# A change to a kernel

A Trainium2 kernel in Tile. Each change is traced through the code before it is run; then its result is given, and at the end why.

## The inputs

From the reference program:

~~~python
D_MODEL = 2048
BATCH = 1
SEQ = 256
DEPTH = 1
DEC_BATCH = 8
DEC_SEQ = 8
PAST_LEN = 1024
PAGE_SIZE = 128
A_HEADS = 8
A_DK = 128
A_DV = 128
A_WIDTH = A_HEADS * A_DV
A_CHUNK = 64
B_HEADS = 8
Q_RANK = 512
KV_RANK = 512
NOPE_DIM = 128
ROPE_DIM = 64
V_DIM = 128
B_WIDTH = B_HEADS * V_DIM
ROPE_THETA = 10000.0
MLA_SCALE = (NOPE_DIM + ROPE_DIM) ** -0.5
Q_BLOCK = 128
D_FF = 4 * D_MODEL
EPS = 1e-6
IN_SIZES = (A_HEADS * A_DK, A_HEADS * A_DK, A_HEADS * A_DV, A_WIDTH, Q_RANK, KV_RANK, ROPE_DIM, D_MODEL, D_MODEL)
IN_COLS = 3 * A_HEADS * A_DK + A_WIDTH + Q_RANK + KV_RANK + ROPE_DIM + 2 * D_MODEL
kernel_name = "hgrn2_mla_gated_hybrid_step"
~~~

The reference program's inputs, by name, type and shape:

~~~text
x_prompt: float32 [1, 256, 2048]
x_sample: float32 [8, 8, 2048]
c_prompt: float32 [1, 2048]
c_sample: float32 [8, 2048]
cache_ckv: float32 [1, 80, 128, 512]
cache_kpe: float32 [1, 80, 128, 64]
state_hgrn: float32 [1, 8, 8, 128, 128]
page_table: int32 [8, 8]
w_ada: float32 [1, 2048, 12288]
b_ada: float32 [1, 12288]
g_pre_mix: float32 [1, 2048]
g_post_mix: float32 [1, 2048]
g_pre_mlp: float32 [1, 2048]
g_post_mlp: float32 [1, 2048]
w_in: float32 [1, 2048, 9280]
lb_logits: float32 [2, 1024]
g_hgrn_norm: float32 [1, 1024]
w_a_out: float32 [1, 1024, 2048]
g_q_norm: float32 [1, 512]
w_q_up: float32 [1, 512, 1536]
g_kv_norm: float32 [1, 512]
w_kv_up: float32 [1, 512, 2048]
w_b_out: float32 [1, 1024, 2048]
w_o: float32 [1, 2048, 2048]
w_up: float32 [1, 2048, 8192]
w_down: float32 [1, 8192, 2048]
~~~

## The kernel

This version passes the check below. Parts that the changes do not touch are left out, as marked.

~~~python
from contextlib import ExitStack
import concourse.bass as bass
import concourse.tile as tile
from concourse import mybir
from concourse._compat import with_exitstack
F32 = mybir.dt.float32
F32R = mybir.dt.float32r
I32 = mybir.dt.int32
U8 = mybir.dt.uint8
AF = mybir.ActivationFunctionType
ALU = mybir.AluOpType
AX = mybir.AxisListType
PSUM = bass.MemoryType.PSUM
DRAM = bass.MemoryType.DRAM
D = 2048
NP = 256
NB = 8
NT = 8
NS = NB * NT
N = NP + NS
P = 128
KF = D // P
NH = 8
DK = 128
RANK = 512
RF = RANK // P
ROPE = 64
DFF = 4 * D
EPS = 1e-6
SCALE = (128 + ROPE) ** -0.5
PAST = 1024
LEVELS = (32, 16, 8, 4, 2, 1)
C_ONES, C_ROT, C_FOLD = 0, 128, 256
C_COS, C_SIN, C_SCAN, C_CAUS = 320, 640, 960, 1280
C_NEW, C_VM, C_PEXP, C_PR, C_E9, C_END = 1408, 1920, 1924, 2052, 2053, 2062
def _consts():
# ... lines 37 to 48 left out
    pos = np.concatenate([np.arange(NP), np.tile(PAST + np.arange(NT), NB)]).astype(np.float32)
    ang = (pos[None, :] * inv[:, None]).astype(np.float32).astype(np.float64)
    c[:, C_COS:C_COS + N] = np.tile(np.cos(ang), (4, 1))
    c[:, C_SIN:C_SIN + N] = np.tile(np.sin(ang), (4, 1))
# ... lines 53 to 72 left out
    return c, masks, np.eye(P, dtype=np.float32)
# ... lines 74 to 83 left out
):
    nc = tc.nc
    dbg = dbg or {}
    def dump(name, ap):
        if name in dbg:
            nc.sync.dma_start(out=dbg[name], in_=ap)
    w_ada, w_in, w_a_out, w_q_up = w_ada[0], w_in[0], w_a_out[0], w_q_up[0]
    w_kv_up, w_b_out, w_o, w_up, w_down = w_kv_up[0], w_b_out[0], w_o[0], w_up[0], w_down[0]
    const = ctx.enter_context(tc.tile_pool(name="const", bufs=1))
    wraw = ctx.enter_context(tc.tile_pool(name="wraw", bufs=3))
    whl = ctx.enter_context(tc.tile_pool(name="whl", bufs=3))
    adap = ctx.enter_context(tc.tile_pool(name="adap", bufs=1))
    acc = ctx.enter_context(tc.tile_pool(name="acc", bufs=4, space=PSUM))
    aux = ctx.enter_context(tc.tile_pool(name="aux", bufs=4, space=PSUM))
    dram = ctx.enter_context(tc.tile_pool(name="dram", bufs=1, space=DRAM))
    cst = const.tile([P, C_END], F32, name="cst")
    ident = const.tile([P, P], F32, name="ident")
    lmask = const.tile([P, len(LEVELS), P], U8, name="lmask")
# ... lines 102 to 106 left out
    def bank(pool=None):
        if pool is acc:
            return acc.tile([P, 512], F32, name="acc")
        return aux.tile([P, 512], F32, name="aux")
    def log_exp_tables(after):
        with tc.issue_after(after.ins):
            nc.scalar.preload_act_table_set("natural_log_exp_and_others")
    def mm(out, lhsT, rhs, start, stop):
        nc.tensor.matmul(out, lhsT=lhsT, rhs=rhs, start=start, stop=stop)
    def transpose(out, in_, k):
        nc.tensor.transpose(out=out, in_=in_, identity=ident[:k, :k])
    def mul(out, a, b, eng=None):
        (eng or nc.vector).tensor_tensor(out=out, in0=a, in1=b, op=ALU.mult)
    def add(out, a, b, eng=None):
        (eng or nc.vector).tensor_tensor(out=out, in0=a, in1=b, op=ALU.add)
    def sub(out, a, b, eng=None):
        (eng or nc.vector).tensor_tensor(out=out, in0=a, in1=b, op=ALU.subtract)
    def split(hi, lo, src):
        nc.scalar.copy(out=hi, in_=src)
        sub(lo, src, hi.bitcast(F32))
    def bc(ap, shape):
        return ap.broadcast_to(shape)
    def load_w(w2d, k0, nk, c0, ncols):
        raw = wraw.tile([P, 2048], F32, name="raw")
        rv = raw[:, 0:nk * ncols].rearrange("p (k c) -> p k c", c=ncols)
        nc.sync.dma_start(
            out=rv, in_=w2d[k0 * P:(k0 + nk) * P, c0:c0 + ncols].rearrange("(k p) c -> p k c", p=P))
        return raw, rv
    def split_w(rv, k0, nk, ncols):
        hi = whl.tile([P, 1024], F32R, name="whi")
        lo = whl.tile([P, 1024], F32R, name="wlo")
        hv = hi[:, 0:nk * ncols].rearrange("p (k c) -> p k c", c=ncols)
        lv = lo[:, 0:nk * ncols].rearrange("p (k c) -> p k c", c=ncols)
        split(hv, lv, rv[:, k0:k0 + nk])
        return hv, lv
    def mm3(out, wh, wl, xh, xl, start, stop):
        mm(out, wh, xh, start, False)
        mm(out, wh, xl, False, False)
        mm(out, wl, xh, False, stop)
    side = {"work": None, "per": 0}
    def advance(n):
        for _ in range(n):
            if side["work"] is not None and next(side["work"], 1) == 1:
                side["work"] = None
    def finish_side():
        while side["work"] is not None:
            advance(1)
    hook = {"every": 0, "n": 0}
    def tick():
        if hook["every"]:
            hook["n"] += 1
            if hook["n"] % hook["every"] == 0:
                next(ada_steps, None)
        advance(side["per"])
    def gemm(w2d, kt0, nkt, c0, xh, xl):
        ps = [bank(acc), bank(acc)]
        for r0 in range(0, nkt, 8):
            raw, rv = load_w(w2d, kt0 + r0, 8, c0, 256)
            for s in range(2):
                hv, lv = split_w(rv, 4 * s, 4, 256)
                for k in range(4):
                    kk = r0 + 4 * s + k
                    for m in range(2):
                        ms = slice(m * P, (m + 1) * P)
                        mm3(ps[m][:, 0:N], hv[:, k, ms], lv[:, k, ms], xh[:, kk], xl[:, kk],
                            kk == 0, kk == nkt - 1)
            tick()
        return ps
    def rstd_of(x, tmp, r):
        nc.scalar.activation(out=tmp, in_=x, func=AF.Ln)
        nc.scalar.activation(out=r, in_=tmp, func=AF.Exp, scale=-0.5)
        mul(tmp, r, r)
        mul(tmp, tmp, x)
        nc.vector.tensor_scalar(out=tmp, in0=tmp, scalar1=-0.5, scalar2=1.5, op0=ALU.mult, op1=ALU.add)
        mul(r, r, tmp)
    def mean_eps(out, ps, n):
        nc.vector.tensor_scalar(out=out, in0=ps, scalar1=1.0 / n, scalar2=EPS, op0=ALU.mult, op1=ALU.add)
    mod = const.tile([P, 96, 9], F32, name="mod")
    vec = const.tile([P, 192], F32, name="vec")
    lbv = const.tile([P, 3, 8], F32, name="lbv")
    cT = const.tile([P, KF, 32], F32, name="cT")
    pidx = const.tile([P, NB], I32, name="pidx")
    V_GPM, V_GPO, V_GPL, V_GPD, V_LB, V_GH, V_GQ, V_GKV, V_BA = 0, 16, 32, 48, 64, 80, 88, 92, 96
    def pool(name, bufs=1, side="left"):
        return tc.tile_pool(name=name, bufs=bufs, side=side, reuse_waits="tile")
    pstack = ExitStack()
    ppool = pstack.enter_context(pool("ppool", 1, "right"))
    part = ppool.tile([P, 4, 2, N], F32, name="part")
    init = ExitStack()
    ip = init.enter_context(tc.tile_pool(name="init", bufs=1, side="right", reuse_waits="tile"))
    ca = ip.tile([P, 2, P], F32, name="ca")
    nc.sync.dma_start(out=ca[:, 0], in_=c_sample.rearrange("b (f c) -> (b f) c", c=P))
    nc.sync.dma_start(out=ca[0:KF, 1], in_=c_prompt.rearrange("o (f c) -> (o f) c", c=P))
    nc.sync.dma_start(out=ident, in_=eye)
    sc_ = ip.tile([P, 2, P], F32, name="sc_")
    nc.vector.memset(cT, 0.0)
    ps = bank()
    for i, n in ((0, P), (1, KF)):
        nc.scalar.activation(out=sc_[0:n, i], in_=ca[0:n, i], func=AF.Sigmoid)
        mul(sc_[0:n, i], sc_[0:n, i], ca[0:n, i])
        transpose(ps[:, i * P:i * P + n], sc_[0:n, i], n)
    nc.vector.tensor_copy(out=cT[:, :, 0:1], in_=ps[:, P:P + KF].rearrange("p (f o) -> p f o", o=1))
    nc.vector.tensor_copy(out=cT[:, :, 1:9], in_=ps[:, 0:P].rearrange("p (b f) -> p f b", f=KF))
    def vcol(base, f):
        return vec[:, base + f:base + f + 1]
    def ada_gen():
        for cc in (4, 0, 5, 1, 6, 2, 7, 3) + tuple(range(8, 24)):
            ps = bank()
            for r0 in range(0, KF, 4):
                raw, rv = load_w(w_ada, r0, 4, cc * 512, 512)
                for k in range(4):
                    mm(ps[32 * k:32 * (k + 1)], cT[:, r0 + k], rv[:, k], r0 == 0, r0 == KF - 4)
                if r0 == KF - 4:
                    row = adap.tile([P, 512], F32, name="adarow")
                    nc.scalar.copy(out=row, in_=ps)
                    p2 = bank()
                    for j in range(4):
                        mm(p2[:, j * 9:(j + 1) * 9], row[:, j * P:(j + 1) * P], cst[:, C_E9:C_E9 + 9], True, True)
                    add(mod[:, 4 * cc:4 * cc + 4], p2[:, 0:36].rearrange("p (j c) -> p j c", c=9),
                        bc(vec[:, V_BA + 4 * cc:V_BA + 4 * cc + 4, None], [P, 4, 9]))
                yield
    ada_steps = ada_gen()
    for _ in range(3):
        next(ada_steps)
    nc.scalar.dma_start(out=cst, in_=consts)
    vrow = ip.tile([96, P], F32, name="vrow")
    brow = ip.tile([96, P], F32, name="brow")
    for src, r0, n in ((g_pre_mix, V_GPM, 16), (g_post_mix, V_GPO, 16), (g_pre_mlp, V_GPL, 16),
                       (g_post_mlp, V_GPD, 16), (lb_logits, V_LB, 16), (g_hgrn_norm, V_GH, 8),
                       (g_q_norm, V_GQ, 4), (g_kv_norm, V_GKV, 4)):
        nc.scalar.dma_start(out=vrow[r0:r0 + n], in_=src.rearrange("o (r c) -> (o r) c", c=P))
    nc.scalar.dma_start(out=brow, in_=b_ada.rearrange("o (r c) -> (o r) c", c=P))
    ptab = ip.tile([8, NB], I32, name="ptab")
    nc.scalar.dma_start(out=ptab, in_=page_table.rearrange("b g -> g b"))
    ps = bank()
    transpose(ps[:, 0:96], vrow, 96)
    transpose(ps[:, 96:192], brow, 96)
    nc.scalar.copy(out=vec, in_=ps[:, 0:192])
    def late_init():
        mraw = ip.tile([P, len(LEVELS), P], F32, name="mraw")
        nc.scalar.dma_start(out=mraw, in_=masks)
        nc.vector.tensor_copy(out=lmask, in_=mraw)
        l0, l1 = vec[:, V_LB:V_LB + 8], vec[:, V_LB + 8:V_LB + 16]
        lm = ip.tile([P, 3, 8], F32, name="lm")
        nc.vector.tensor_tensor(out=lm[:, 2], in0=l0, in1=l1, op=ALU.max)
        sub(lm[:, 0], l0, lm[:, 2])
        sub(lm[:, 1], l1, lm[:, 2])
        nc.scalar.activation(out=lm[:, 0:2], in_=lm[:, 0:2], func=AF.Exp)
        add(lm[:, 2], lm[:, 0], lm[:, 1])
        nc.vector.reciprocal(out=lm[:, 2], in_=lm[:, 2])
        mul(lbv[:, 0], lm[:, 0], lm[:, 2])
        nc.vector.tensor_scalar(out=lbv[:, 1], in0=lbv[:, 0], scalar1=-1.0, scalar2=1.0, op0=ALU.mult, op1=ALU.add)
        ptf = ip.tile([8, NB], F32, name="ptf")
        nc.vector.tensor_copy(out=ptf, in_=ptab)
        ps = bank()
        mm(ps[:, 0:NB], cst[0:8, C_PEXP:C_PEXP + P], ptf, True, True)
        pif = ip.tile([P, NB], F32, name="pif")
        nc.vector.tensor_scalar(out=pif, in0=ps[:, 0:NB], scalar1=16.0, scalar2=cst[:, C_PR:C_PR + 1],
                                op0=ALU.mult, op1=ALU.add)
        nc.vector.tensor_copy(out=pidx, in_=pif)
    def mod_gain(m0, g0, plus_one, f0=0, nf=KF):
        v = mod[:, m0 + f0:m0 + f0 + nf]
        if plus_one:
            nc.vector.tensor_scalar(out=v, in0=v, scalar1=1.0, scalar2=None, op0=ALU.add)
        mul(v, v, bc(vec[:, g0 + f0:g0 + f0 + nf, None], [P, nf, 9]))
    def smp(t):
        return t[:, :, NP:N].rearrange("p f (b t) -> p f b t", t=NT)
    def mods(m0, f0, nf):
        return bc(mod[:, m0 + f0:m0 + f0 + nf, 1:9, None], [P, nf, NB, NT])
    SH1, SC1, GT1, SH2, SC2, GT2 = 0, 16, 32, 48, 64, 80
    oA = dram.tile([P, NH, N], F32, name="oA")
    oB = dram.tile([P, NH, N], F32, name="oB")
    hstack = ExitStack()
    hpool = hstack.enter_context(pool("hpool"))
    hh = hpool.tile([P, KF, N], F32R, name="hh")
    hl = hpool.tile([P, KF, N], F32R, name="hl")
    kstack = ExitStack()
    keep = kstack.enter_context(pool("keep"))
    ckvT = keep.tile([P, RF, N], F32, name="ckvT")
    kpeT = keep.tile([P, N], F32, name="kpeT")
    ckvs = keep.tile([NS, RANK], F32, name="ckvs")
    xsm = x_sample.rearrange("b t d -> (b t) d")
    TOK = ((0, 0, P), (1, P, P), (2, NP, NS))
    qst_stack = ExitStack()
    mq = qst_stack.enter_context(pool("mq"))
    qst = mq.tile([P, 6, NB, NS], F32, name="qst")
    lrstack = ExitStack()
    lr = lrstack.enter_context(pool("lr"))
    kvd = ckvT
    qn = lr.tile([P, RF, N], F32, name="qn")
    qd = qn
    kr = lr.tile([P, N], F32, name="kr")
    def partial(q, cols, outs):
        raw = wraw.tile([P, 2048], F32, name="raw")
        rv = raw.rearrange("p (k c) -> p k c", c=512)
        rows = w_in[q * 512:(q + 1) * 512]
        if cols[1] == cols[0] + 256:
            nc.sync.dma_start(out=rv, in_=rows[:, cols[0]:cols[0] + 512].rearrange("(k p) c -> p k c", p=P))
        else:
            for i, c0 in enumerate(cols):
                nc.sync.dma_start(out=rv[:, :, 256 * i:256 * (i + 1)],
                                  in_=rows[:, c0:c0 + 256].rearrange("(k p) c -> p k c", p=P))
        ps = [bank(acc) for _ in range(4)]
        for s in range(2):
            hv, lv = split_w(rv, 2 * s, 2, 512)
            for k in range(2):
                kk = 4 * q + 2 * s + k
                for m in range(4):
                    ms = slice(m * P, (m + 1) * P)
                    mm3(ps[m][:, 0:N], hv[:, k, ms], lv[:, k, ms], hh[:, kk], hl[:, kk],
                        kk % 4 == 0, kk % 4 == 3)
        for m in range(4):
            if q == 0:
                nc.scalar.copy(out=outs[m], in_=ps[m][:, 0:N])
            else:
                add(outs[m], outs[m], ps[m][:, 0:N])
    def partial_kpe(q):
        raw, rv = load_w(w_in, 4 * q, 4, 5120, 64)
        hi = whl.tile([P, 1024], F32R, name="whi")
        lo = whl.tile([P, 1024], F32R, name="wlo")
        hv = hi[:, 0:512].rearrange("p (k o c) -> p k o c", o=2, c=64)
        lv = lo[:, 0:512].rearrange("p (k o c) -> p k o c", o=2, c=64)
        split(hv, lv, bc(rv[:, :, None, :], [P, 4, 2, 64]))
        ps = bank(acc)
        for k in range(4):
            ks = slice(k * P, (k + 1) * P)
            mm3(ps[:, 0:N], hi[:, ks], lo[:, ks], hh[:, 4 * q + k], hl[:, 4 * q + k], k == 0, k == 3)
        if q == 0:
            nc.scalar.copy(out=kr, in_=ps[:, 0:N])
        else:
            add(kr, kr, ps[:, 0:N])
    def steps(q, n):
        if q < 3:
            for _ in range(n):
                next(ada_steps)
    with pool("xp") as xp:
        hraw = xp.tile([P, KF, N], F32, name="hraw")
        xt = [xp.tile([P, D], F32, name=f"xt{i}") for i in range(3)]
        junk = xp.tile([P, D], F32, name="junk")
        ssq = xp.tile([P, 3], F32, name="ssq")
        rr = xp.tile([P, 3], F32, name="rr")
        tt = xp.tile([P, 3], F32, name="tt")
        for i, t0, n in TOK:
            nc.sync.dma_start(out=xt[i][0:n], in_=x_prompt[0, t0:t0 + n] if i < 2 else xsm)
            if i == 0:
                next(ada_steps)
        nc.vector.memset(ssq, 1.0)
        for i, t0, n in TOK:
            sq_ = nc.scalar.activation(out=junk[0:n], in_=xt[i][0:n], func=AF.Square, accum_out=ssq[0:n, i:i + 1])
        log_exp_tables(sq_)
        mean_eps(ssq, ssq, D)
        rstd_of(ssq, tt, rr)
        for i, t0, n in TOK:
            nc.vector.tensor_scalar(out=xt[i][0:n], in0=xt[i][0:n], scalar1=rr[0:n, i:i + 1], scalar2=None,
                                    op0=ALU.mult)
        for f in range(KF):
            ps = bank()
            fs = slice(f * P, (f + 1) * P)
            for i, t0, n in TOK:
                transpose(ps[:, t0:t0 + n], xt[i][0:n, fs], n)
            nc.scalar.copy(out=hraw[:, f], in_=ps[:, 0:N])
            if f % 4 == 3:
                next(ada_steps)
        late_init()
        for q in range(4):
            f0 = 4 * q
            mod_gain(SC1, V_GPM, True, f0, 4)
            hs = hraw[:, f0:f0 + 4]
            mul(smp(hs), smp(hs), mods(SC1, f0, 4), nc.gpsimd)
            add(smp(hs), smp(hs), mods(SH1, f0, 4), nc.gpsimd)
            for f in range(f0, f0 + 4):
                nc.vector.tensor_scalar(out=hraw[:, f, 0:NP], in0=hraw[:, f, 0:NP], scalar1=mod[:, SC1 + f, 0:1],
                                        scalar2=mod[:, SH1 + f, 0:1], op0=ALU.mult, op1=ALU.add)
            split(hh[:, f0:f0 + 4], hl[:, f0:f0 + 4], hs)
            partial(q, (4608, 4864), [kvd[:, f] for f in range(4)])
            steps(q, 2)
            partial(q, (4096, 4352), [qd[:, f] for f in range(4)])
            steps(q, 2)
            partial_kpe(q)
            partial(q, (0, 1024), [part[:, 0, 0], part[:, 0, 1], part[:, 1, 0], part[:, 1, 1]])
            steps(q, 2)
            partial(q, (2048, 3072), [part[:, 2, 0], part[:, 2, 1], part[:, 3, 0], part[:, 3, 1]])
            steps(q, 2)
        dump("h", hraw)
    init.close()
    with pool("lr2", 2) as lr2:
        for t, g0, dst in ((kvd, V_GKV, ckvT), (qd, V_GQ, qn)):
            sq = lr2.tile([P, RF, N], F32, name="lrsq")
            mul(sq, t, t)
            ps = bank()
            for f in range(RF):
                mm(ps[:, 0:N], ones, sq[:, f], f == 0, f == RF - 1)
            xx = lr2.tile([P, N], F32, name="lrx")
            tm = lr2.tile([P, N], F32, name="lrm")
            r = lr2.tile([P, N], F32, name="lrr")
            mean_eps(xx, ps[:, 0:N], RANK)
            rstd_of(xx, tm, r)
            for f in range(RF):
                nc.vector.scalar_tensor_tensor(out=dst[:, f], in0=t[:, f], scalar=vcol(g0, f), in1=r,
                                               op0=ALU.mult, op1=ALU.mult)
        ps = bank()
        mm(ps[:, 0:N], rot, kr, True, True)
        k2 = lr2.tile([P, N], F32, name="k2")
        mul(k2, ps[:, 0:N], sin)
        mul(kpeT, kr, cos)
        add(kpeT, kpeT, k2)
        for i, t0, n in TOK:
            ps = bank()
            for f in range(RF):
                transpose(ps[0:n, f * P:(f + 1) * P], ckvT[:, f, t0:t0 + n], P)
            if i < 2:
                ct = lr2.tile([P, RANK], F32, name="ctok")
                nc.scalar.copy(out=ct, in_=ps)
                nc.scalar.dma_start(out=ckv_p[0, 0, t0:t0 + n], in_=ct)
            else:
                nc.scalar.copy(out=ckvs, in_=ps[0:NS])
                nc.scalar.dma_start(out=ckv_s[0].rearrange("b t c -> (b t) c"), in_=ckvs)
        ps = bank()
        for i, t0, n in TOK:
            transpose(ps[0:n, i * 64:(i + 1) * 64], kpeT[0:64, t0:t0 + n], 64)
        kt = lr2.tile([P, 3, 64], F32, name="ktok")
        nc.scalar.copy(out=kt[:, 0:2], in_=ps[:, 0:128].rearrange("p (i c) -> p i c", c=64))
        nc.scalar.copy(out=kt[0:NS, 2], in_=ps[0:NS, 128:192])
# ... lines 430 to 434 left out
    with pool("mp") as mp, pool("mp2", 2) as mp2:
        qh = mp.tile([P, RF, N], F32R, name="qh")
        ql = mp.tile([P, RF, N], F32R, name="ql")
        split(qh, ql, qn)
        ch = mp.tile([P, RF, NP], F32R, name="ch")
        cl = mp.tile([P, RF, NP], F32R, name="cl")
        split(ch, cl, ckvT[:, :, 0:NP])
        def mla_proj(i):
            raw = wraw.tile([P, 2048], F32, name="raw")
# ... lines 444 to 447 left out
            wt = mp2.tile([P, 2, RANK], F32, name="wt")
# ... lines 449 to 454 left out
            for s in range(2):
                hi = whl.tile([P, 1024], F32R, name="whi")
                lo = whl.tile([P, 1024], F32R, name="wlo")
# ... lines 458 to 467 left out
            qnt = mp2.tile([P, 2, N], F32, name="qnt")
            for m in range(2):
                nc.scalar.copy(out=qnt[:, m], in_=ps[m][:, 0:N])
            qr = mp2.tile([P, N], F32, name="qr")
            qp = mp2.tile([P, N], F32, name="qp")
            q2 = mp2.tile([P, N], F32, name="q2")
# ... lines 474 to 482 left out
            knT = mp2.tile([P, 2, NP], F32, name="knT")
# ... lines 484 to 496 left out
            vv = mp2.tile([P, 2, 2, P], F32, name="vv")
# ... lines 498 to 509 left out
        def prompt_scores(i, m, qnt, qp, knT):
            half = slice(m * 64, (m + 1) * 64)
            psc = bank()
            for o, t, s in ((0, 0, 0), (1, 1, 1), (2, 1, 0)):
                os_, ts_, ss = (slice(a * P, (a + 1) * P) for a in (o, t, s))
                mm(psc[:, os_], qnt[:, m, ts_], knT[:, m, ss], True, False)
                mm(psc[:, os_], qp[half, ts_], kpeT[half, ss], False, True)
            S = mp2.tile([P, 3, P], F32, name="Sp")
            add(S[:, 0:2], psc[:, 0:256].rearrange("p (o s) -> p o s", o=2),
                bc(cst[:, None, C_CAUS:C_CAUS + P], [P, 2, P]))
            nc.scalar.copy(out=S[:, 2], in_=psc[:, 256:384])
            mx = mp2.tile([P, 4], F32, name="mxp")
            nc.vector.tensor_reduce(out=mx[:, 0:1], in_=S[:, 0], axis=AX.X, op=ALU.max)
            nc.vector.tensor_reduce(out=mx[:, 1:2], in_=S[:, 1:3], axis=AX.XY, op=ALU.max)
            nc.vector.tensor_scalar(out=mx[:, 0:2], in0=mx[:, 0:2], scalar1=-SCALE, scalar2=None, op0=ALU.mult)
            nc.scalar.activation(out=S[:, 0], in_=S[:, 0], func=AF.Exp, scale=SCALE, bias=mx[:, 0:1],
                                 accum_out=mx[:, 2:3])
            nc.scalar.activation(out=S[:, 1:3], in_=S[:, 1:3], func=AF.Exp, scale=SCALE, bias=mx[:, 1:2],
                                 accum_out=mx[:, 3:4])
            nc.vector.reciprocal(out=mx[:, 2:4], in_=mx[:, 2:4])
            nc.vector.tensor_scalar(out=S[:, 0], in0=S[:, 0], scalar1=mx[:, 2:3], scalar2=None, op0=ALU.mult)
            nc.vector.tensor_scalar(out=S[:, 1:3], in0=S[:, 1:3], scalar1=mx[:, 3:4], scalar2=None, op0=ALU.mult)
            return S
        def prompt_values(i, m, S, vv):
            hd = 2 * i + m
            pt = bank()
            for o, d in ((0, 0), (2, 1), (1, 2)):
                transpose(pt[:, d * P:(d + 1) * P], S[:, o], P)
            PT = mp2.tile([P, 3, P], F32, name="PTp")
            nc.scalar.copy(out=PT, in_=pt[:, 0:384].rearrange("p (o s) -> p o s", o=3))
            po = bank()
            mm(po[:, 0:P], vv[:, 0, m], PT[:, 0], True, True)
            mm(po[:, P:NP], vv[:, 0, m], PT[:, 1], True, False)
            mm(po[:, P:NP], vv[:, 1, m], PT[:, 2], False, True)
            ob = mp2.tile([P, NP], F32, name="ob")
            nc.vector.tensor_copy(out=ob, in_=po[:, 0:NP])
            nc.scalar.dma_start(out=oB[:, hd, 0:NP], in_=ob)
        pend = None
        for i in range(NH // 2):
            qnt, qp, knT, vv = mla_proj(i)
            if pend:
                for m in range(2):
                    prompt_values(i - 1, m, pend[0][m], pend[1])
            pend = ([prompt_scores(i, m, qnt, qp, knT) for m in range(2)], vv)
        for m in range(2):
            prompt_values(NH // 2 - 1, m, pend[0][m], pend[1])
    lrstack.close()
    ostack = ExitStack()
    olp = ostack.enter_context(pool("olp"))
    olat = olp.tile([P, RF, NH, NS], F32, name="olat")
    ckv_rows = cache_ckv[0].rearrange("n (g j) c -> (n g) (j c)", j=8)
    kpe_rows = cache_kpe[0].rearrange("n (g j) c -> (n g) (j c)", j=8)
    with pool("sr", 3) as sr, pool("sc", 2) as sc, pool("s1") as s1:
        def cp(i, out, in_):
            if i % 2:
                nc.vector.tensor_copy(out=out, in_=in_)
            else:
                nc.scalar.copy(out=out, in_=in_)
        def fold(S, psc, cs, n, mask=None):
            S2 = s1.tile([NS, 512], F32, name="Ss2")
            nc.scalar.copy(out=S2[:, 0:n], in_=psc[64:P, 0:n])
            if mask is not None:
                add(S2[:, 0:n], S2[:, 0:n], mask)
            add(S[:, cs], psc[0:64, 0:n], S2[:, 0:n])
        def sample_scores(b):
            off = bass.IndirectOffsetOnAxis(ap=pidx[:, b:b + 1], axis=0)
            kraw = sc.tile([P, 8, 64], F32, name="kraw")
            nc.gpsimd.indirect_dma_start(out=kraw.rearrange("p j c -> p (j c)"), out_offset=None, in_=kpe_rows,
                                         in_offset=off)
            S = sc.tile([NS, PAST + NS], F32, name="Ss")
            craws = []
            for hf in range(2):
                if hf:
                    craw = wraw.tile([P, 2048], F32, name="raw").rearrange("p (j c) -> p j c", c=RANK)
                else:
                    craw = sr.tile([P, 4, RANK], F32, name="craw")
                craws.append(craw)
                nc.gpsimd.indirect_dma_start(out=craw.rearrange("p j c -> p (j c)"), out_offset=None,
                                             in_=ckv_rows, in_offset=off, element_offset=hf * 4 * RANK)
            for hf in range(2):
# ... lines 590 to 592 left out
                for f in range(RF):
# ... lines 594 to 596 left out
                    th = sc.tile([P, 512], F32, name="th", bufs=4)
# ... lines 598 to 606 left out
                kt = sc.tile([P, 2, P], F32, name="ktp")
# ... lines 608 to 618 left out
            mx = sc.tile([NS, 2], F32, name="mxs")
# ... lines 620 to 625 left out
        def sample_values(b, S, craws):
# ... lines 627 to 630 left out
            PT = sc.tile([P, 9, 64], F32, name="PTs")
# ... lines 632 to 634 left out
            for j in range(8):
                g = j % 2
                mm(po[64 * g:64 * (g + 1)], PT[:, j], craws[j // 4][:, j % 4], j < 2, j == 7)
            mm(po[0:64], PT[0:64, 8], ckvs, False, True)
            ot = s1.tile([P, RANK], F32, name="ot")
            nc.scalar.copy(out=ot, in_=po)
            pt = bank()
            for f in range(RF):
                mm(pt[:, f * 64:(f + 1) * 64], ot[:, f * P:(f + 1) * P], cst[:, C_FOLD:C_FOLD + 64], True, True)
            nc.vector.tensor_copy(out=olat[:, :, :, b * NT:(b + 1) * NT],
                                  in_=pt[:, 0:256].rearrange("p (f h t) -> p f h t", f=4, h=NH))
# ... lines 646 to 652 left out
        for i in range(NH // 2):
            raw = wraw.tile([P, 2048], F32, name="raw")
            rv = raw[:, 0:1024].rearrange("p (k h c) -> p k h c", k=4, h=2)
            for m in range(2):
                nc.sync.dma_start(out=rv[:, :, m], in_=w_kv_up[:, (2 * i + m) * 256 + P:(2 * i + m + 1) * 256].rearrange(
                    "(k p) c -> p k c", p=P))
            po = bank()
            for m in range(2):
                for f in range(RF):
                    mm(po[:, m * 64:(m + 1) * 64], rv[:, f, m], olat[:, f, 2 * i + m], f == 0, f == RF - 1)
            ob = s1.tile([P, 2, NS], F32, name="obs")
            nc.scalar.copy(out=ob, in_=po[:, 0:128].rearrange("p (h t) -> p h t", h=2))
            nc.scalar.dma_start(out=oB[:, 2 * i:2 * i + 2, NP:N], in_=ob)
    ostack.close()
    qst_stack.close()
    kstack.close()
    def sigmoid_to(out, in_):
        return nc.scalar.activation(out=out, in_=in_, func=AF.Sigmoid)
    def hg_proj(hp, two):
        t = {}
        for kind, nm in ((1, "fg"), (0, "qT"), (3, "sg"), (2, "vT")):
            if hp == 0:
                t[nm + "r"] = part[:, kind]
                t[nm] = two.tile([P, 2, N], F32, name=nm) if nm != "vT" else None
                continue
            d = two.tile([P, 2, N], F32, name=nm)
            ps = gemm(w_in, 0, KF, 1024 * kind + 256 * hp, hh, hl)
            for h in range(2):
                nc.scalar.copy(out=d[:, h], in_=ps[h][:, 0:N])
            t[nm] = t[nm + "r"] = d
        return t
    def hg_math(hp, tl, two, one):
        hA, hB = 2 * hp, 2 * hp + 1
        def t2():
            return [P, 2, N]
        def blocks(t, T, u):
            return t[:, :, 0:T].rearrange("p h (n u) -> p h n u", u=u)
        fg, qT, sg, vT = tl["fg"], tl["qT"], tl["sg"], tl["vTr"]
        kT = two.tile(t2(), F32, name="kT")
# ... lines 692 to 694 left out
        log_exp_tables(sig)
        mul(qT, tl["qTr"], kT, nc.gpsimd)
        for h in range(2):
            hd = 2 * hp + h
            nc.vector.tensor_scalar(out=fg[:, h], in0=fg[:, h], scalar1=lbv[:, 1, hd:hd + 1],
                                    scalar2=lbv[:, 0, hd:hd + 1], op0=ALU.mult, op1=ALU.add)
        nc.vector.tensor_scalar(out=kT, in0=fg, scalar1=-1.0, scalar2=1.0, op0=ALU.mult, op1=ALU.add)
        nc.vector.tensor_scalar(out=fg, in0=fg, scalar1=2.0 ** -63, scalar2=None, op0=ALU.max)
        nc.scalar.activation(out=fg, in_=fg, func=AF.Ln)
        bb = one.tile(t2(), F32, name="bb")
        for h in range(2):
            nc.vector.tensor_tensor_scan(out=bb[:, h], data0=scanm, data1=fg[:, h], initial=0.0,
                                         op0=ALU.mult, op1=ALU.add)
        S0 = []
        for h in range(2):
            s0 = two.tile([P, NB, DK], F32, name="S0")
            nc.scalar.dma_start(out=s0, in_=state_hgrn[0, :, 2 * hp + h].rearrange("b k v -> k b v"))
            S0.append(s0)
        nlev = len(LEVELS)
        Xs = {}
        def level_operand(n):
            m = LEVELS[n]
            T = N if 2 * m <= NT else NP
            X = one.tile(t2(), F32, name="X", bufs=3)
            bv, xv, kv, qv = (blocks(t, T, 2 * m) for t in (bb, X, kT, qT))
            ref = bc(bv[:, :, :, m - 1:m], [P, 2, T // (2 * m), m])
            sub(xv[:, :, :, 0:m], ref, bv[:, :, :, 0:m])
            sub(xv[:, :, :, m:2 * m], bv[:, :, :, m:2 * m], ref)
            nc.scalar.activation(out=X[:, :, 0:T], in_=X[:, :, 0:T], func=AF.Exp)
            mul(xv[:, :, :, 0:m], xv[:, :, :, 0:m], kv[:, :, :, 0:m], nc.gpsimd)
            mul(xv[:, :, :, m:2 * m], xv[:, :, :, m:2 * m], qv[:, :, :, m:2 * m], nc.gpsimd)
            Xs[n] = X
        level_operand(0)
        yield
        vtok = one.tile([P, 2, 2, DK], F32, name="vtok")
        vs = one.tile([NS, 2, DK], F32, name="vs")
        ps, ps2 = bank(), bank()
# ... lines 732 to 735 left out
        nc.scalar.copy(out=vtok, in_=ps.rearrange("p (h t v) -> p h t v", h=2, t=2))
        nc.scalar.copy(out=vs, in_=ps2[0:NS, 0:256].rearrange("p (h v) -> p h v", h=2))
        level_operand(1)
        yield
        A = one.tile([P, 4, P], F32, name="A")
        As = one.tile([NS, 2, NS], F32, name="As")
        pS = bank()
        ps = bank()
# ... lines 744 to 749 left out
        kt = one.tile(t2(), F32, name="kt")
        qt = one.tile(t2(), F32, name="qt")
        eP = one.tile([P, 2, 4], F32, name="eP")
        eS = one.tile([P, 2, NB], F32, name="eS")
        bP = bb[:, :, 0:NP].rearrange("p h (n u) -> p h n u", u=64)
        bS = bb[:, :, NP:N].rearrange("p h (n u) -> p h n u", u=NT)
        for n in range(nlev):
            X = Xs.pop(n)
# ... lines 758 to 786 left out
        ps = bank()
# ... lines 788 to 797 left out
        e23 = one.tile([P, 2], F32, name="e23")
        mul(e23, eP[:, :, 2], eP[:, :, 3])
        yield
        ktok = one.tile([P, 2, 2, DK], F32, name="ktok")
        ks = one.tile([NS, 2, DK], F32, name="ks")
        ps, ps2 = bank(), bank()
# ... lines 804 to 807 left out
        nc.scalar.copy(out=ktok, in_=ps.rearrange("p (h t v) -> p h t v", h=2, t=2))
        nc.scalar.copy(out=ks, in_=ps2[0:NS, 0:256].rearrange("p (h v) -> p h v", h=2))
        yield
        ps = bank()
# ... lines 812 to 814 left out
        S1 = one.tile([P, 2, DK], F32, name="S1")
        Sf = one.tile([P, 2, DK], F32, name="Sf")
        nc.scalar.copy(out=S1, in_=ps[:, 0:256].rearrange("p (h v) -> p h v", h=2))
# ... lines 818 to 822 left out
        o = one.tile(t2(), F32, name="o")
        sq = one.tile(t2(), F32, name="osq")
        for h in range(2):
# ... lines 826 to 834 left out
            vx = one.tile([NS, 4, DK], F32, name="vx")
            mul(vx, bc(vs[:, h, None, :], [NS, 4, DK]), bc(cst[0:NS, C_VM:C_VM + 4, None], [NS, 4, DK]), nc.gpsimd)
            yield
            Sn = one.tile([P, NB, DK], F32, name="Sn")
            pss = [bank(), bank()]
            for g in range(2):
                gs = slice(32 * g, 32 * (g + 1))
                mm(pss[g], ks[gs, h], vx[gs], True, True)
            for g in range(2):
                for b in range(4):
                    bb_ = 4 * g + b
                    nc.vector.scalar_tensor_tensor(out=Sn[:, bb_], in0=S0[h][:, bb_], scalar=eS[:, h, bb_:bb_ + 1],
                                                   in1=pss[g][:, b * P:(b + 1) * P], op0=ALU.mult, op1=ALU.add)
            nc.scalar.dma_start(out=s_s[0, :, hA + h].rearrange("b k v -> k b v"), in_=Sn)
        mul(sq, o, o, nc.gpsimd)
        yield
        xx = one.tile(t2(), F32, name="ox")
        r = one.tile(t2(), F32, name="or")
        for h in range(2):
            ps = bank()
            mm(ps[:, 0:N], ones, sq[:, h], True, True)
            mean_eps(xx[:, h], ps[:, 0:N], DK)
        rstd_of(xx, sq, r)
        for h in range(2):
            nc.vector.scalar_tensor_tensor(out=o[:, h], in0=o[:, h], scalar=vcol(V_GH, hA + h), in1=r[:, h],
                                           op0=ALU.mult, op1=ALU.mult)
        mul(o, o, sg, nc.gpsimd)
        nc.scalar.dma_start(out=oA[:, hA:hB + 1], in_=o)
    def gates(g):
        for c0, nm in ((7232, "gb"), (5184, "ga")):
            ps = gemm(w_in, 0, KF, c0 + 256 * g, hh, hl)
            s = gsp.tile([P, 2, N], F32, name=nm)
            for m in range(2):
                sigmoid_to(s[:, m], ps[m][:, 0:N])
            gate[(nm, g)] = s
    gate = {}
    hook["every"] = 1
    side["per"] = 2
    with pool("hg2", 2) as hg2, pool("hg1", 1) as hg1:
        for hp in range(NH // 2):
            tl = hg_proj(hp, hg2)
            finish_side()
            side["work"] = hg_math(hp, tl, hg2, hg1)
            advance(1)
            if hp == 0:
                pstack.close()
                gstack0 = ExitStack()
                gsp = gstack0.enter_context(pool("gsp", 3, "right"))
        hook["every"] = 2
        gates(0)
        gates(1)
        finish_side()
    mgstack = ExitStack()
    mg = mgstack.enter_context(pool("mg", 1, "right"))
    mh = mg.tile([P, KF, N], F32R, name="mh")
    ml = mg.tile([P, KF, N], F32R, name="ml")
    with pool("gt") as gt:
        ah = gt.tile([P, NH, N], F32R, name="ah")
        al = gt.tile([P, NH, N], F32R, name="al")
        bh = gt.tile([P, NH, N], F32R, name="bh")
        bl = gt.tile([P, NH, N], F32R, name="bl")
        for src, dh, dl in ((oB, bh, bl), (oA, ah, al)):
            for f0 in range(0, NH, 2):
                hr = gt.tile([P, 2, N], F32, name="hr")
                nc.scalar.dma_start(out=hr, in_=src[:, f0:f0 + 2])
                split(dh[:, f0:f0 + 2], dl[:, f0:f0 + 2], hr)
        gates(2)
        for g in range(8):
            for w, vh, vl, nm in ((w_b_out, bh, bl, "gb"), (w_a_out, ah, al, "ga")):
                ps = gemm(w, 0, 8, 256 * g, vh, vl)
                s = gate[(nm, g)]
                for m in range(2):
                    mul(s[:, m], s[:, m], ps[m][:, 0:N])
            s, s2 = gate.pop(("gb", g)), gate.pop(("ga", g))
            add(s, s, s2, nc.gpsimd)
            split(mh[:, 2 * g:2 * g + 2], ml[:, 2 * g:2 * g + 2], s)
            if g + 3 < 8:
                gates(g + 3)
    hook["every"] = 0
    hstack.close()
    mod_gain(GT1, V_GPO, False)
    mod_gain(SC2, V_GPL, True)
    fstack = ExitStack()
    xkeep = fstack.enter_context(pool("xkeep"))
    x1 = [xkeep.tile([P, D], F32, name=f"x1_{i}") for i in range(3)]
    def out_tile(pl, pl2, ps, f, m, m0, zt, ssum, first, banks):
        if first:
            nc.scalar.activation(out=ssum, in_=ps, func=AF.Square)
        else:
            t = pl2.tile([P, N], F32, name="sqt")
            nc.scalar.activation(out=t, in_=ps, func=AF.Square)
            add(ssum, ssum, t, nc.gpsimd)
        zg = pl2.tile([P, N], F32, name="zg")
        nc.scalar.activation(out=zg[:, 0:NP], in_=ps[:, 0:NP], func=AF.Copy, scale=mod[:, m0 + f, 0:1])
        mul(zg[:, NP:N].rearrange("p (b t) -> p b t", t=NT), ps[:, NP:N].rearrange("p (b t) -> p b t", t=NT),
            bc(mod[:, m0 + f, 1:9, None], [P, NB, NT]))
        for i, t0, n in TOK:
            dst = banks[0][:, m, i] if i < 2 else banks[1][0:NS, m]
            transpose(dst, zg[:, t0:t0 + n], P)
    def out_banks():
        return bank().rearrange("p (m i c) -> p m i c", m=2, i=2), \
            bank()[:, 0:256].rearrange("p (m c) -> p m c", m=2)
    def out_store(banks, zt, g):
        for m in range(2):
            fs = slice((2 * g + m) * P, (2 * g + m + 1) * P)
            nc.vector.tensor_copy(out=zt[0][:, fs], in_=banks[0][:, m, 0])
            last_ = nc.scalar.copy(out=zt[1][:, fs], in_=banks[0][:, m, 1])
        nc.vector.tensor_copy(out=zt[2][0:NS, 2 * g * P:(2 * g + 2) * P], in_=banks[1][0:NS].rearrange("p m c -> p (m c)"))
        return last_
    def tok_rstd(pl, ssum):
        ps = bank()
        for i, t0, n in TOK:
            mm(ps[0:n, i:i + 1], ssum[:, t0:t0 + n], ones[:, 0:1], True, True)
        xx = pl.tile([P, 3], F32, name="trx")
        tm = pl.tile([P, 3], F32, name="trt")
        r = pl.tile([P, 3], F32, name="trr")
        nc.vector.memset(xx, 1.0)
        mean_eps(xx[:, 0:2], ps[:, 0:2], D)
        mean_eps(xx[0:NS, 2:3], ps[0:NS, 2:3], D)
        rstd_of(xx, tm, r)
        return r
    with pool("zp") as zp, pool("zp2", 2) as zp2:
        zt = [zp.tile([P, D], F32, name=f"zt{i}") for i in range(3)]
        ssum = zp.tile([P, N], F32, name="ssum")
# ... lines 959 to 969 left out
        ssq2 = zp.tile([P, 3], F32, name="ssq2")
        r2 = zp.tile([P, 3], F32, name="r2")
        t2_ = zp.tile([P, 3], F32, name="t2_")
        junk = zp.tile([P, D], F32, name="junk2")
# ... lines 974 to 989 left out
        gh = gp.tile([P, KF, N], F32R, name="gh")
        gl = gp.tile([P, KF, N], F32R, name="gl")
        for q0 in range(0, KF, 4):
            t = zp2.tile([P, 4, N], F32, name="h2t")
# ... lines 994 to 1004 left out
    with pool("ml1") as ml1, pool("ml2", 2) as ml2:
        za = ml1.tile([P, KF, N], F32, name="za")
        ssum = ml1.tile([P, N], F32, name="ssum3")
        NCH = 8
        hook["every"] = 4
        for c in range(NCH):
            last = c == NCH - 1
            uh = ml2.tile([P, 8, N], F32R, name="uh")
            ul = ml2.tile([P, 8, N], F32R, name="ul")
            for g in range(4):
                ps = gemm(w_up, 0, KF, c * 1024 + 256 * g, gh, gl)
                for m in range(2):
                    u = ml2.tile([P, N], F32, name="u")
# ... lines 1018 to 1023 left out
            if last:
# ... lines 1025 to 1027 left out
                zt = [tp.tile([P, D], F32, name=f"zu{i}") for i in range(3)]
# ... lines 1029 to 1052 left out
_INS = ["x_prompt", "x_sample", "c_prompt", "c_sample", "cache_ckv", "cache_kpe", "state_hgrn", "page_table",
        "w_ada", "b_ada", "g_pre_mix", "g_post_mix", "g_pre_mlp", "g_post_mlp", "w_in", "lb_logits", "g_hgrn_norm",
        "w_a_out", "g_q_norm", "w_q_up", "g_kv_norm", "w_kv_up", "w_b_out", "w_o", "w_up", "w_down"]
_OUTS = [(1, 256, 2048), (8, 8, 2048), (1, 1, 256, 512), (1, 1, 256, 64), (1, 1, 8, 128, 128),
         (1, 8, 8, 512), (1, 8, 8, 64), (1, 8, 8, 128, 128)]
def kernel(**inputs):
# ... lines 1059 to 1067 left out
    for name, a in named:
        a = _np.ascontiguousarray(a)
        arrays[f"in_{name}_dram"] = a
        args.append(nc.dram_tensor(f"in_{name}_dram", a.shape, _mybir.dt.from_np(a.dtype), kind="ExternalInput").ap())
    for i, shape in enumerate(_OUTS):
        args.append(nc.dram_tensor(f"out_{i}_dram", shape, _mybir.dt.float32, kind="ExternalOutput").ap())
# ... lines 1074 to 1078 left out
~~~

## The check

Each version is built for the chip and then run in the instruction-level simulator with its race detector on. The run must end, and the outputs must be finite and agree with the reference within bounds. A version can fail by a data race, a semaphore race, a deadlock, NaN or inf, wrong values, a read of memory that it has not written, or a refusal by the build. The simulator fills memory that was never written with NaN and refuses most reads of bytes that still belong to an earlier tile. Tile gives a tile its slot at its first write; tiles of one tag take their slots in the order in which the code first writes them, while other ready work may be reordered; a deadlock over slots is found when the kernel is built. The race detector takes semaphore waits and drains, with what follows from them, as order. Queue order serves between TensorE's matmuls and transposes, except in the row-tile case below; on another engine it does not order a compute instruction's write after an earlier compute instruction's read, whatever the distance. It also counts as data races, when nothing orders them, two engines on one PSUM bank and 32-partition quadrant, reads included; two matmuls from different row tiles of one tiling mode into one bank and quadrant; and two Pool instructions in which different Q7 cores both read or both write the same 16 partitions, the cores being counted from each operand's start partition. A wait on an engine's compute instruction covers its earlier compute instructions. Most reads of SBUF or PSUM bytes last written under another tensor's name are refused, padding included.

## Change 1, to the kernel above

~~~diff
--- before.py
+++ after.py
@@ -126,8 +126,8 @@
         sub(lo, src, hi.bitcast(F32))
     def bc(ap, shape):
         return ap.broadcast_to(shape)
-    def load_w(w2d, k0, nk, c0, ncols):
-        raw = wraw.tile([P, 2048], F32, name="raw")
+    def load_w(w2d, k0, nk, c0, ncols, src=None):
+        raw = (src or wraw).tile([P, 2048], F32, name="raw")
         rv = raw[:, 0:nk * ncols].rearrange("p (k c) -> p k c", c=ncols)
         nc.sync.dma_start(
             out=rv, in_=w2d[k0 * P:(k0 + nk) * P, c0:c0 + ncols].rearrange("(k p) c -> p k c", p=P))
@@ -209,11 +209,12 @@
     nc.vector.tensor_copy(out=cT[:, :, 1:9], in_=ps[:, 0:P].rearrange("p (b f) -> p f b", f=KF))
     def vcol(base, f):
         return vec[:, base + f:base + f + 1]
+    araw = [wraw]
     def ada_gen():
         for cc in (4, 0, 5, 1, 6, 2, 7, 3) + tuple(range(8, 24)):
             ps = bank()
             for r0 in range(0, KF, 4):
-                raw, rv = load_w(w_ada, r0, 4, cc * 512, 512)
+                raw, rv = load_w(w_ada, r0, 4, cc * 512, 512, araw[0])
                 for k in range(4):
                     mm(ps[32 * k:32 * (k + 1)], cT[:, r0 + k], rv[:, k], r0 == 0, r0 == KF - 4)
                 if r0 == KF - 4:
@@ -276,6 +277,7 @@
     SH1, SC1, GT1, SH2, SC2, GT2 = 0, 16, 32, 48, 64, 80
     oA = dram.tile([P, NH, N], F32, name="oA")
     oB = dram.tile([P, NH, N], F32, name="oB")
+    part1 = dram.tile([P, 4, 2, N], F32, name="part1")
     hstack = ExitStack()
     hpool = hstack.enter_context(pool("hpool"))
     hh = hpool.tile([P, KF, N], F32R, name="hh")
@@ -339,20 +341,22 @@
         if q < 3:
             for _ in range(n):
                 next(ada_steps)
-    with pool("xp") as xp:
-        hraw = xp.tile([P, KF, N], F32, name="hraw")
-        xt = [xp.tile([P, D], F32, name=f"xt{i}") for i in range(3)]
-        junk = xp.tile([P, D], F32, name="junk")
-        ssq = xp.tile([P, 3], F32, name="ssq")
-        rr = xp.tile([P, 3], F32, name="rr")
-        tt = xp.tile([P, 3], F32, name="tt")
+    xstack = ExitStack()
+    xp = xstack.enter_context(pool("xp"))
+    hraw = xp.tile([P, KF, N], F32, name="hraw")
+    with pool("xq") as xq:
+        xt = [xq.tile([P, D], F32, name=f"xt{i}") for i in range(3)]
+        junk = hraw.rearrange("p f n -> p (f n)")
+        ssq = xq.tile([P, 3], F32, name="ssq")
+        rr = xq.tile([P, 3], F32, name="rr")
+        tt = xq.tile([P, 3], F32, name="tt")
         for i, t0, n in TOK:
             nc.sync.dma_start(out=xt[i][0:n], in_=x_prompt[0, t0:t0 + n] if i < 2 else xsm)
-            if i == 0:
-                next(ada_steps)
+        next(ada_steps)
         nc.vector.memset(ssq, 1.0)
         for i, t0, n in TOK:
-            sq_ = nc.scalar.activation(out=junk[0:n], in_=xt[i][0:n], func=AF.Square, accum_out=ssq[0:n, i:i + 1])
+            sq_ = nc.scalar.activation(out=junk[0:n, i * D // 2:i * D // 2 + D], in_=xt[i][0:n], func=AF.Square,
+                                       accum_out=ssq[0:n, i:i + 1])
         log_exp_tables(sq_)
         mean_eps(ssq, ssq, D)
         rstd_of(ssq, tt, rr)
@@ -368,26 +372,37 @@
             if f % 4 == 3:
                 next(ada_steps)
         late_init()
+    def modulate(q):
+        f0 = 4 * q
+        mod_gain(SC1, V_GPM, True, f0, 4)
+        hs = hraw[:, f0:f0 + 4]
+        mul(smp(hs), smp(hs), mods(SC1, f0, 4), nc.gpsimd)
+        add(smp(hs), smp(hs), mods(SH1, f0, 4), nc.gpsimd)
+        for f in range(f0, f0 + 4):
+            nc.vector.tensor_scalar(out=hraw[:, f, 0:NP], in0=hraw[:, f, 0:NP], scalar1=mod[:, SC1 + f, 0:1],
+                                    scalar2=mod[:, SH1 + f, 0:1], op0=ALU.mult, op1=ALU.add)
+        split(hh[:, f0:f0 + 4], hl[:, f0:f0 + 4], hs)
+    with pool("sraw", 3) as sraw, pool("p2", 1, "right") as p2:
+        partb = p2.tile([P, 4, 2, N], F32, name="partb")
+        araw[0] = sraw
+        modulate(0)
         for q in range(4):
-            f0 = 4 * q
-            mod_gain(SC1, V_GPM, True, f0, 4)
-            hs = hraw[:, f0:f0 + 4]
-            mul(smp(hs), smp(hs), mods(SC1, f0, 4), nc.gpsimd)
-            add(smp(hs), smp(hs), mods(SH1, f0, 4), nc.gpsimd)
-            for f in range(f0, f0 + 4):
-                nc.vector.tensor_scalar(out=hraw[:, f, 0:NP], in0=hraw[:, f, 0:NP], scalar1=mod[:, SC1 + f, 0:1],
-                                        scalar2=mod[:, SH1 + f, 0:1], op0=ALU.mult, op1=ALU.add)
-            split(hh[:, f0:f0 + 4], hl[:, f0:f0 + 4], hs)
             partial(q, (4608, 4864), [kvd[:, f] for f in range(4)])
             steps(q, 2)
             partial(q, (4096, 4352), [qd[:, f] for f in range(4)])
             steps(q, 2)
             partial_kpe(q)
-            partial(q, (0, 1024), [part[:, 0, 0], part[:, 0, 1], part[:, 1, 0], part[:, 1, 1]])
-            steps(q, 2)
-            partial(q, (2048, 3072), [part[:, 2, 0], part[:, 2, 1], part[:, 3, 0], part[:, 3, 1]])
-            steps(q, 2)
-        dump("h", hraw)
+            for kind in range(4):
+                if kind == 3 and q < 3:
+                    modulate(q + 1)
+                partial(q, (1024 * kind, 1024 * kind + 256),
+                        [pt_[:, kind, j] for pt_ in (part, partb) for j in range(2)])
+                if q == 3:
+                    nc.scalar.dma_start(out=part1[:, kind], in_=partb[:, kind])
+                steps(q, (2, 1, 1, 0)[kind])
+        araw[0] = wraw
+    dump("h", hraw)
+    xstack.close()
     init.close()
     with pool("lr2", 2) as lr2:
         for t, g0, dst in ((kvd, V_GKV, ckvT), (qd, V_GQ, qn)):
@@ -551,6 +566,8 @@
                 for m in range(2):
                     prompt_values(i - 1, m, pend[0][m], pend[1])
             pend = ([prompt_scores(i, m, qnt, qp, knT) for m in range(2)], vv)
+            next(ada_steps)
+            next(ada_steps)
         for m in range(2):
             prompt_values(NH // 2 - 1, m, pend[0][m], pend[1])
     lrstack.close()
@@ -676,9 +693,12 @@
                 t[nm] = two.tile([P, 2, N], F32, name=nm) if nm != "vT" else None
                 continue
             d = two.tile([P, 2, N], F32, name=nm)
-            ps = gemm(w_in, 0, KF, 1024 * kind + 256 * hp, hh, hl)
-            for h in range(2):
-                nc.scalar.copy(out=d[:, h], in_=ps[h][:, 0:N])
+            if hp == 1:
+                nc.sync.dma_start(out=d, in_=part1[:, kind])
+            else:
+                ps = gemm(w_in, 0, KF, 1024 * kind + 256 * hp, hh, hl)
+                for h in range(2):
+                    nc.scalar.copy(out=d[:, h], in_=ps[h][:, 0:N])
             t[nm] = t[nm + "r"] = d
         return t
     def hg_math(hp, tl, two, one):
@@ -880,7 +900,6 @@
                 pstack.close()
                 gstack0 = ExitStack()
                 gsp = gstack0.enter_context(pool("gsp", 3, "right"))
-        hook["every"] = 2
         gates(0)
         gates(1)
         finish_side()
@@ -898,6 +917,7 @@
                 hr = gt.tile([P, 2, N], F32, name="hr")
                 nc.scalar.dma_start(out=hr, in_=src[:, f0:f0 + 2])
                 split(dh[:, f0:f0 + 2], dl[:, f0:f0 + 2], hr)
+        hook["every"] = 2
         gates(2)
         for g in range(8):
             for w, vh, vl, nm in ((w_b_out, bh, bl, "gb"), (w_a_out, ah, al, "ga")):
~~~

### Trace

1. Hunks in the diff's order.
 - `load_w` gains `src` and takes tag `raw` from `(src or wraw)`.
 - `araw = [wraw]`; `ada_gen` passes `araw[0]`.
 - New DRAM tile `part1` [P,4,2,N].
 - `xp` is kept by `xstack` and holds `hraw`; `xt`, `ssq`, `rr`, `tt` move to `xq`; `junk` becomes a view of `hraw`; one ada step moves after the three loads.
 - `modulate(q)` is split out and called one quarter ahead; pools `sraw` (3) and `p2` (right) open; `partb` is new; column pairs, outputs, step counts and the stores to `part1` change.
 - Two ada steps are added per MLA iteration.
 - `hg_proj` at `hp == 1` loads from `part1` and runs no gemm.
 - `hook["every"] = 2` moves from before `gates(0)` to before `gates(2)`.

2. `load_w` and `araw`. The generator reads `araw[0]` at each step. `araw[0] = sraw` is set inside the `with`, and `araw[0] = wraw` precedes its end. Could an ada step use `sraw` after closing? At q=3, `steps` does nothing, and the line resets the list before `sraw` ends. Each raw tile is consumed in its own step, so none crosses the boundary.

3. `junk`. `hraw` has 16*320 = 5120 columns. The ranges are `i*1024 : i*1024+2048`: 0–2048, 1024–3072, 2048–4096, all inside. The Square outputs overlap each other, but all are ScalarE writes to one named tile and nobody reads them. Each `hraw[:, f]` is later fully overwritten by `nc.scalar.copy(out=hraw[:, f], in_=ps[:, 0:N])`, also on ScalarE, with dependencies tracked by tile access. The name is the same, so no foreign bytes are read. For i=2 only 64 rows of `xt[2]` are written and read.

4. Space at the new peak, in bytes per partition.
 - Const: 8256+512+768+3456+768+96+2048+32 = 15936. `wraw` 24576, `whl` 24576, `adap` 2048. Fixed total 67136.
 - Left: `hh`,`hl` 40960; `keep` 8448; `qst` 12288; `lr` 6400; `hraw` 20480; `sraw` 24576; sum 113152.
 - Right: `part` 10240; `ip` 1024+1024+512+512+32+3072+96+32+32 = 6336; `partb` 10240; sum 26816.
 - Total 207104, against about 208 KiB; about 5,700 are left.
 A second measure is the unchanged `gt` phase: 67136 + `hpool` 40960 + `gsp` 15360 + `mg` 40960 + `gt` 43520 = 207936. That phase already fits and is larger, with the same unseen const lines. The new peak therefore fits. The earlier `xq` phase is 67136+16576+68096+20480+24576+96 = 196960.

5. Pool nesting. Left: `hpool, keep, mq, lr, xp`, then `xq` opens and closes, then `sraw` opens and closes, then `xstack.close()`. Right: `ppool, init, p2`; `p2` ends before `init.close()`. Both sides are last-in first-out. `late_init` takes its `ip` tiles before `p2` opens. `sraw` reuses the bytes of `xq`, and `reuse_waits="tile"` makes its writers wait for the `xt` readers.

6. Does `modulate` read `mod` before it is written? Chunks come as 4,0,5,1,6,2,7,3, four steps each. Steps before the loop: 3+1+4 = 8, so chunks 4 and 0 are complete: SC1 16–19 and SH1 0–3, what `modulate(0)` needs. In q=0 the steps before `kind == 3` are 2+2+2+1+1 = 8, total 16: chunks 5 and 1, needed by `modulate(1)`. At q=1 the total is 24 (6, 2); at q=2 it is 32 (7, 3). Each is exactly sufficient. `kind` 3 adds 0.

7. `hh` coverage. `modulate(q+1)` is traced before `partial(q, kind 3)`, which reads `hh[:, 4q..4q+3]`, while modulate writes the next four. These are disjoint. Each quarter of `hh` is written before its first partial.

8. Column mapping. `cols = (1024*kind, 1024*kind+256)` satisfies `cols[1] == cols[0] + 256`, so one load of 512 columns follows. Outputs in order are `part[:,kind,0]`, `part[:,kind,1]`, `partb[:,kind,0]`, `partb[:,kind,1]`, for columns +0, +128, +256, +384. The removed gemm at hp=1 used `1024*kind + 256*1`, heads 2 and 3: exactly `partb`. `part` keeps columns 1024*kind for all four kinds, as before. q=0 copies and q=1..3 add, so every element is initialised.

9. `part1`. At q=3, after the last add, `nc.scalar.dma_start(out=part1[:, kind], in_=partb[:, kind])` runs for kinds 0..3: complete. The load `nc.sync.dma_start(out=d, in_=part1[:, kind])` has shape [P,2,N] on both sides and stays fp32. The issuing engines differ, and the Trainium skill's DMA page says only the completion semaphore orders a DMA reading what another wrote. `part1` is a tile of the tracked DRAM pool, like `oA` and `oB`, so the wait is generated. Reuse of `partb` bytes waits for the tile's readers too.

10. MLA steps. Ada count goes 32 to 40 over four iterations of two. After i=0 a chunk is half done and its aux bank stays held through `mla_proj(1)`, `prompt_values(0)` and `prompt_scores(1)`. Can four aux banks run out? The printed users hold one (`psc`) or two (`pt`, `po`), which with ada's makes three. `mla_proj` is partly left out; no printed line shows it holding four aux tiles. The ada matmuls into the held bank read only `cT` and a `wraw` tile, so the holder likely depends on nothing that it blocks. The chunk closes after i=1 with its own `p2` bank, again within four.

11. hp=1 in the hybrid part. With no gemm there is no tick, so `hg_math(0)` stands at its first yield until `finish_side()`. Ada stands at 40, a multiple of 4, so no ada bank is held during that run. Slots of `fg`, `qT`, `sg`, `vT` in `hg2`: hp=0 uses the first, the loads the second. hp=2 needs the first again; `hg_math(0)` is wholly traced by then. `S0` has two slots, both used by hp=0; `hg_math(1)` asks after `hg_math(0)` is finished. No cycle follows.

12. `part` after `pstack.close()`: `vTr` is still read in `hg_math(0)` after the close. The overlaying `gsp` tiles are first written in `gates(0)`, traced after those reads, and the tile-wise release waits for them. The change moves the reads relative to hp=1's loads only.

13. Ada totals. 40 + 16 (hp 2, 3) = 56, + 8 ticks of `gates(0)`,`gates(1)` = 64, + (4+16+20)/2 = 20 gives 84. `mod_gain(SC2)` needs chunks up to 19, that is 80 steps: met. The remaining 12 are met by the ticks at `every = 4` in the MLP. `next(ada_steps, None)` tolerates exhaustion. The count is a multiple of 4 at each `finish_side()` (40, 48, 56, 64), so for `hg_math(1)` and `hg_math(2)` the aux pattern of interleaving repeats the older alignment.

14. Weighing. No fault was found. The riskiest new access is the read of `part1` at hp=1, closed by the four stores under `if q == 3` to a tracked DRAM tile. What remains open is aux pressure inside the partly hidden `mla_proj`. The forecast is that the version passes.

Verdict before the run: it passes the check (chance of passing: 90 in 100).

### Result

The version passed the check.

## Why change 1 passed

A near version read memory that it had not written, or went out of bounds:

~~~text
RuntimeError: Attempt to read data for sbuf tensor mod_78 (id: 9) accessed memory that's partially uninitialized
~~~

From that version to this one:

~~~diff
--- before.py
+++ after.py
@@ -567,4 +567,6 @@
                     prompt_values(i - 1, m, pend[0][m], pend[1])
             pend = ([prompt_scores(i, m, qnt, qp, knT) for m in range(2)], vv)
+            next(ada_steps)
+            next(ada_steps)
         for m in range(2):
             prompt_values(NH // 2 - 1, m, pend[0][m], pend[1])
~~~

The weak place is the supply of `mod` chunks. `ada_gen` fills four columns of `mod` per four steps. `mod_gain(SC2, V_GPL, True)` reads columns 64 to 79, so chunks 16 to 19 must exist, which takes 80 steps.

Change 1 replaces the hp=1 gemms by loads from `part1`, and their 8 ticks, each one ada step at `hook["every"] = 1`, go with them. Steps up to `mod_gain` are now: 32 before the MLA loop, 8 from the two `next(ada_steps)` in each of its four iterations, 16 at hp 2 and 3, 8 in `gates(0)` and `gates(1)`, and 20 from the 40 ticks at `hook["every"] = 2`. That makes 84.

The near version lacks only the two `next(ada_steps)` lines. It reaches 76 steps, so chunk 19, columns 76 to 79, is unwritten when `mod_gain` reads 64 to 79. Its message, `mod_78` "partially uninitialized", fits. It does not name the reading instruction, so `mod_gain(SC2, ...)` is the likely reader. The deciding rule is the check's refusal to read unwritten memory, shown by the message; the step counts come from the code.

On a chip. No chip run of this version is shown, and a pass in the simulator leaves that open.

The trace in hindsight. The forecast was right. Step 13 decided it: 40 + 16 + 8 + 20 = 84 steps against 80 needed for chunk 19; the recount agrees. Step 6 also holds: 8, 16, 24 and 32 steps meet the four `modulate` calls exactly. The byte sums in step 4 recount to 207104, 207936 and 196960. One detail of step 11 is false: at hp=0 the code makes no `vT` tile (`if nm != "vT" else None`), so the load at hp=1 takes the first `vT` slot and hp=2 the second; this leaves its conclusion unchanged. Step 10 rested partly on the left-out lines of `mla_proj` for the count of aux banks; the pass settles that doubt for the build and the simulator, as it does the space sum of step 4 and the `part1` wait of step 9.

To carry over. When a change removes gemms that drive a background generator through `tick()`, recount the generator's steps up to each reader of its output, with the tick period in force in each phase, and compare them with the chunks that reader needs.
